# A change to a kernel

A Trainium2 kernel in raw Bass. Each change is traced through the code before it is run; then its result is given, and at the end why.

## The inputs

From the reference program:

~~~python
D_MODEL = 1024
BATCH = 1
SEQ = 256
DEPTH = 2
PLE_DIM = 256
HEAD_DIM = 64
DIFF_HEADS = 4
DSA_HEADS = 8
IDX_HEADS = 8
IDX_DIM = 64
TOPK_MAX = 256
N_GROUPS = 4
EXPERTS_PER_GROUP = 8
TOP_K_IN_GROUP = 2
D_EXPERT = 256
ROPE_THETA = 500000.0
ROT_DIM = HEAD_DIM // 4
Q_BLOCK = 128
LN_EPS = 1e-5
NEG_INF = -1e30
ALPHA = (2 * DEPTH) ** 0.25
BETA = (8 * DEPTH) ** -0.25
DIFF_WIDTH = DIFF_HEADS * 2 * HEAD_DIM
DSA_WIDTH = DSA_HEADS * HEAD_DIM
SPLIT_SIZES = (DIFF_WIDTH, DIFF_WIDTH, DIFF_WIDTH, DSA_WIDTH, DSA_WIDTH, DSA_WIDTH,
               IDX_HEADS * IDX_DIM, IDX_DIM, IDX_HEADS, D_MODEL, D_MODEL)
W_IN_COLS = sum(SPLIT_SIZES)
MLA_HEADS = 8
MLA_Q_RANK = 256
MLA_KV_RANK = 128
MLA_NOPE = 64
MLA_ROPE = 32
MLA_V = 64
MOBA_HEADS = 8
MOBA_HEAD_DIM = 64
MOBA_BLOCK = 256
MOBA_TOPK = 3
MOBA_Q_CHUNK = 32
RET_HEADS = 4
RET_QK_DIM = 64
RET_V_DIM = 128
RET_CHUNK = 128
RET_THETA = 10000.0
PARTIAL_ROPE_DIV = 4
ATTN_Q_BLOCK = 128
D_FF = 4 * D_MODEL
NORM_EPS = 1e-6
def setup_inputs(seed=0):
    out = dict(first_inputs(seed))
    for name, value in second_inputs(seed + 1).items():
        if name != "x":
            out[name + "_2"] = value
    return out
def setup_inputs(seed=0):
    import zlib
    import numpy as np
    out = dict(_drawn_inputs(seed))
    spreads = {}
    factors = {'diff_subln_g': 6.784,
     'b_route_group': 3.896,
     'b_route_expert': 4.376,
     'attn_norm_2': 2.962,
     'mla_q_norm_2': 8.0,
     'mla_kv_norm_2': 8.0,
     'ret_gn_w_2': 6.491,
     'ret_gn_b_2': 6.42,
     'final_norm_2': 7.451,
     'mlp_norm_2': 5.239}
    for name, (base, spread) in spreads.items():
        noise = np.random.default_rng([zlib.crc32(name.encode()), seed]).standard_normal(out[name].shape)
        drawn = base * np.exp(spread * noise) if base else spread * noise
        out[name] = __import__('jax').numpy.asarray(drawn.astype(out[name].dtype))
    for name, factor in factors.items():
        out[name] = (out[name] * factor).astype(out[name].dtype)
    return out
~~~

## The kernel

This version passes the check below. Parts that the changes do not touch are left out, as marked.

~~~python
import math
from contextlib import ExitStack
import numpy as np
import concourse.bass as bass
from concourse import mybir
F32 = mybir.dt.float32
F32R = mybir.dt.float32r
I32 = mybir.dt.int32
U32 = mybir.dt.uint32
ALU = mybir.AluOpType
ACT = mybir.ActivationFunctionType
AX = mybir.AxisListType
P = 128
S = 256
T = S // P
D = 1024
KD = D // P
DEPTH = 2
NG, EPG, NE, DE = 4, 8, 32, 256
NR = NG + NE
TOPK = 64
ALPHA = (2 * DEPTH) ** 0.25
LN_EPS = 1e-5
NORM_EPS = 1e-6
GN_EPS = 1e-5
NEG = -1e30
GONE = -3e38
MAGIC = 12582912.0
INDEX_STEPS = 8 + 1 + 2 * (TOPK // 8) + 2
ROUTE_ORDER, ROUTE_LATE, ROUTE_ACT = (*range(8), *range(10, 22), 26, 28), (8, 9, 22, 23, 24, 25, 27), (3, 14)
PARTS = [(0, 320), (320, 352), (672, 352)]
DFF = 4096
# ... lines 33 to 36 left out
IQ = 292
BLK = 2048
RING = 3
PAIRS = 3
CAP = 64
SLOTS = 2 * S
WORDS = DEPTH * (D * (W1["gb"] + D) + 2 * 512 * D + D * D + D * (NG + NE) + 256 * D + D * D + NE * 3 * D * DE
                 + D * (W2["g2"] + D) + 256 * 768 + P * 1024 + 3 * 512 * D + D * D + 2 * D * DFF)
def offsets(table):
    at, out = 0, {}
    for name, n in table:
        out[name] = (at, n)
        at += n
    return out, at
COLS = [(n, l, m) for l in range(DEPTH) for n, m in
# ... lines 52 to 54 left out
COL_AT, COL_N = offsets([((n, l), m) for n, l, m in COLS])
ROWS = [(n, l) for l in range(DEPTH) for n in ("ln1_g", "ln1_b", "ln2_g", "ln2_b", "small")] + [("final_norm_2", None)]
SMALL = ["b_route_group", "b_route_expert", "diff_lambda"]
C_TABLE = [("ident", 128), ("caus", 128), ("invf", 8), ("iota8", 8), ("nhalf", 8)]
# ... lines 59 to 62 left out
C_AT, C_N = offsets(C_TABLE)
# ... lines 64 to 66 left out
CX_AT = {n: (C_N + a, m) for at in (C1_AT, C2_AT) for n, (a, m) in at.items()} | C_AT
def width(spec):
    return sum(kt * (c1 - c0) for _, _, _, kt, c0, c1 in spec)
def pos_of(i):
    return ((i % 2) + 2 * (i // 4)) * 2 + (i // 2) % 2
class Step:
    def __init__(self, kind, **fields):
        self.kind = kind
        self.l = self.i = self.u = self.name = self.c = self.t = self.src = None
        for name, value in fields.items():
            object.__setattr__(self, name, value)
class Plan:
    def __init__(self, order):
        self.order = order
        self.steps, self.specs = [], []
        self.owner = []
        self.turns = 0
        self.fetched, self.split_no, self.split_block = [], {}, []
        self.buffers = [(f"ring{i}", None) for i in range(RING)]
        self.lent = {f"ring{i}" for i in range(RING)}
        self.spare, self.pace, self.lead, self.todo = [], 1, 0, []
        self.owners = {}
        self.held = {}
        self.limit = 3
    def add(self, kind, **fields):
        s = Step(kind, **fields)
        self.steps.append(s)
        return s
    def bank(self, owner):
        self.owner.append(owner)
        return len(self.owner) - 1
    def either(self):
        self.turns += 1
        return "act" if self.turns % 2 else "dve"
    def use(self, what, owner):
        self.owners.setdefault(what, []).append(owner)
        return len(self.owners[what]) - 1
    def now(self, what):
        return len(self.owners[what]) - 1
    def spread_out(self, n):
        for _ in range(min(n, len(self.spare))):
            kind, fields = self.spare.pop(0)
            self.add(kind, **fields)
    def no_more_than(self, n):
        self.spread_out(max(len(self.spare) - n, 0))
    def fill(self, n=1):
        for _ in range(min(n, len(self.todo))):
            self.todo.pop(0)()
    @staticmethod
    def is_raw(spec):
        return spec[0][0] == "w_exp_down"
    def lend(self, name, lender, at=0):
        self.lent.add(name)
        self.buffers.insert(at, (name, lender))
    def first(self, *names):
        self.buffers.sort(key=lambda b: b[0] not in names)
    def last_in(self, name):
        i = max((n for n, f in enumerate(self.fetched) if f == name), default=0)
        return i, self.is_raw(self.specs[i] if self.order is None else self.order[i])
    def recall(self, *names):
        self.lent.difference_update(names)
        self.buffers = [b for b in self.buffers if b[0] in self.lent]
    def give_back(self, i):
        name = self.fetched[i]
        if name in self.lent:
            self.buffers.append((name, i))
    def take(self, *spec):
        spec = list(spec)
        self.spread_out(self.lead)
        i = len(self.specs)
        self.specs.append(spec)
        order = self.order
        raw = self.is_raw(spec)
        ahead = [] if order is None else [j for j in range(i + 1, min(i + 4, len(order))) if not self.is_raw(order[j])][:min(2 + raw, self.limit)]
        for j in [i] + ahead:
            while len(self.fetched) <= j:
                n = len(self.fetched)
                name, before = self.buffers.pop(0)
                self.fetched.append(name)
                self.add("fetch", i=n, spec=spec if order is None else order[n], buffer=name, before=before)
            at = spec if order is None else order[j]
            if not self.is_raw(at) and j not in self.split_no:
                m = self.split_no[j] = len(self.split_block)
                self.split_block.append(j)
                self.add("split", i=j, m=m, n=width(at), buffer=self.fetched[j])
                self.give_back(j)
        self.spread_out(self.pace)
        return i
    def release(self, i):
        if self.is_raw(self.specs[i]):
            self.give_back(i)
    def wide(self, w, name, l, c, c0, n, src, owner="act", row=None, **fields):
        u = []
        def block(h):
            i = self.take((w, (l if row is None else row,), 4 * h, 4, c0, c0 + n))
            if h == 0:
                u.extend(self.bank(owner) for _ in range(T))
            self.add("wide", name=name, l=l, c=c, h=h, n=n, i=i, u=u, src=src, **fields)
            self.release(i)
        return [lambda: block(0), lambda: block(1)]
    def parts(self, l, c):
        u, (c0, n) = [], PARTS[c]
        names = [("w_ple_gate", c0, c0 + n)]
        if c == 0:
            names = [("w_route_group", 0, NG), ("w_route_expert", 0, NE)] + names
        def block(h):
            i = self.take(*((name, (l,), k, 1, a, b) for k in range(4 * h, 4 * h + 4) for name, a, b in names))
            if h == 0:
                u.extend(self.bank("act") for _ in range(T))
            self.add("wide", name="ple_gate", l=l, c=c, h=h, n=sum(b - a for _, a, b in names), i=i, u=u, src=("ln1", l))
            self.release(i)
            if c == 0 and h:
                self.add("router", l=l, u=u)
        return [lambda: block(0), lambda: block(1)]
    def columns(self, w, name, l, c0, n, src):
        for c in range(n // 512):
            for f in self.wide(w, name, l, c, c0 + 512 * c, 512, src):
                f()
    def turn(self, name, l, n, width_, **fields):
        for g in range(0, n, 4):
            owner = self.either()
            self.add("turn", name=name, l=l, g=g // 4, first=g, n=min(4, n - g), w=width_, owner=owner, u=self.bank(owner), **fields)
    def turn_split(self, name, l, n, at=0, **fields):
        pairs = range(2 * at, 2 * at + n, 2)
        if name not in ("ln1", "ln2", "o2"):
            for j in pairs:
                self.add("turn_split", name=name, l=l, j=j // 2, n=min(2, 2 * at + n - j), u=self.bank("dve"), **fields)
            return
        for a in range(0, len(pairs), 2):
            for j in pairs[a:a + 2]:
                self.add("turn_split", name=name, l=l, j=j // 2, n=2, u=self.bank("dve" if j // 2 % 2 else "act"), **fields)
            for j in pairs[a:a + 2]:
                self.add("shifted_split", name=name, l=l, j=j // 2, n=2, **fields)
    def gates(self, w, l, g, c0, src):
        use = self.use("GT", "dve")
        def block(j):
            i = self.take((w, (l,), 0, KD, c0 + 256 * j, c0 + 256 * (j + 1)))
            self.add("gate", l=l, g=g, c=j, i=i, u=self.bank("act"), src=src, use=use)
            self.release(i)
        return [lambda j=j: block(j) for j in range(4)]
    def branch(self, w, l, src, g, fa):
        gt, xt = self.now("GT"), self.now("XT")
        def block(h):
            i = self.take((w, (l,), 0, 4, 512 * h, 512 * (h + 1)))
            self.add("branch", l=l, src=src, g=g, c=h, i=i, u=[self.bank("dve"), self.bank("dve")], fa=fa, gt=gt, xt=xt)
            self.release(i)
        return [lambda h=h: block(h) for h in range(2)]
# ... lines 214 to 238 left out
    def turn_p(self, att, l, t, heads, p):
        nk = t + 1
        pt = self.use("PT", "pe")
        groups = 1 if att == "ret" or (att == "diff" and t == 0) else 2
        per = heads // groups * nk
        for g in range(groups):
            for first in range(0, per, 4):
                owner = "act" if att == "diff" else self.either()
                self.add("turn_p", name=att, l=l, t=t, g=g, first=g * per + first, n=min(4, per - first), owner=owner,
                         ends=g == groups - 1 and first + 4 >= per, u=self.bank(owner), p=p, pt=pt)
    def first_layer(self, l):
# ... lines 250 to 287 left out
        def diff_out():
            fa = self.use("FA", "pe")
            self.turn_split("oa", l, 4, o=self.now("O"), fa=fa)
            self.todo.extend(self.branch("w_branch_diff", l, "oa", "ga", fa))
            self.todo.extend(self.gates("w_in", l, "gb", W1["gb"], src))
# ... lines 293 to 305 left out
        fa = self.use("FA", "pe")
        self.add("merged", l=l, stage=1, last="ob", h=1, fa=fa)
        for c in range(2):
            for f in self.wide("w_out", "w_out", l, c, 512 * c, 512, ("merged", 1, l), owner="dve", fa=fa):
                f()
            if c == 0:
                self.add("load_p", l=l, xt=self.now("XT"))
        self.add("normed", name="ln1", l=l, n=D)
        i = self.take(("w_ple", (l,), 0, 2, 0, D))
        gt = self.use("GT", "pe")
        for c in range(4):
            self.add("ple", l=l, c=c, i=i, u=self.bank("act"), gt=gt)
        self.release(i)
        u = len(self.owner) - 4
        xt = self.use("XT", "pe")
        for c in range(2):
            self.add("ple_out", l=l, c=c, u=u + c, gt=gt)
        for j in range(2):
            self.turn_split("ln1", l, 4, at=2 * j, xt=xt)
            if j == 0:
                for c in range(2):
                    self.add("ple_out", l=l, c=2 + c, u=u + 2 + c, gt=gt)
        self.pace = 0
        blocks = [f for c in range(3) for f in self.parts(l, c)]
        xs = self.use("FA", "pe")
        for c, self.lead in enumerate((0, 0, 12, 18, 18, 0)):
            if c == 4:
                self.first("YA", "YB")
# ... lines 334 to 336 left out
            if c == 0:
                self.add("x_hi", l=l, fa=xs)
                self.add("x_lo", l=l)
            if c == 1:
                self.spare.extend(("route", dict(l=l, t=t, n=n)) for n in ROUTE_ORDER for t in range(T))
        self.pace, self.lead = 1, 0
        self.add("slots", l=l, p=self.use("P", "pe"))
        self.add("affine", name="ln1", l=l, scp=self.use("scp", "dve"))
        for k in range(KD):
            self.add("gather", l=l, c=k, u=self.bank("act"), owner="act", fa=xs)
            if k % 4 == 3:
                self.add("tokens_of", l=l, e=0, h=k // 4, u=len(self.owner))
            if k == 3:
# ... lines 350 to 395 left out
        self.limit = 3
# ... lines 397 to 401 left out
    def down(self, l, e):
        i = self.take(("w_exp_down", (l, e // EPG, e % EPG), 0, 2, 0, D))
        self.add("down", l=l, e=e, i=i, u=self.bank("act"), pt=self.now("PT"), gt=self.now("GT"))
        self.release(i)
# ... lines 406 to 436 left out
        def ret_gate(j):
            i = self.take((w, (l,), 0, KD, W2["rg"] + 256 * j, W2["rg"] + 256 * (j + 1)))
            self.add("ret_gate", l=l, c=j, i=i, u=self.bank("dve"), src=src)
            self.release(i)
# ... lines 441 to 446 left out
        def mla_out():
            fa = self.use("FA", "pe")
            self.turn_split("o0", l, 4, o=self.now("O"), fa=fa)
            self.todo.extend(self.branch("w_branch_mla_2", l, "o0", "g0", fa))
            self.todo.extend(self.gates(w, l, "g1", W2["g1"], src))
# ... lines 452 to 482 left out
        xt = self.use("XT", "pe")
# ... lines 484 to 510 left out
        self.turned, self.gathered = {}, {}
# ... lines 512 to 519 left out
class Signal:
    def __init__(self, sem, key, table, by=1):
        self.sem, self.key, self.table, self.by, self.n = sem, key, table, by, 0
        self.known = ("walked",) in table
    def inc(self, *names):
        self.n += self.by
        for name in names:
            self.table[self.key, name] = self.n
        return self.sem, self.by
    def at(self, name):
        if name[-1] == -1:
            return 0
        return self.table[self.key, name] if self.known else self.table.get((self.key, name), 1)
class Waiter:
    def __init__(self, eng):
        self.eng, self.passed = eng, {}
    def wait_ge(self, signal, *name):
        self.reach(signal, signal.at(name) if name else signal.n)
    def reach(self, signal, value):
        if self.passed.get(signal.key, 0) < value:
            self.eng.wait_ge(signal.sem, value)
            self.passed[signal.key] = value
def build(nc, plan, table, wts, rows, cols, consts, pos, x0, x0T, pT, out):
    ctx = ExitStack()
    with ctx:
        def sb(name, *shape, dt=F32):
            return ctx.enter_context(nc.sbuf_tensor(name, [P, *shape], dt))
        def signal(name, by=1):
            return Signal(ctx.enter_context(nc.semaphore(name)), name, table, by)
        pe_done, act_done, dve_done, pool_done = (signal(f"{n}_done") for n in ("pe", "act", "dve", "pool"))
# ... lines 550 to 557 left out
        X = sb("X", T, D)
        XT = [sb(f"XT{i}", KD, S, dt=F32R) for i in "hl"]
        FA = sb("FA", 4096, dt=F32R)
        WS = [[sb(f"WS{i}{j}", BLK, dt=F32R) for i in "hl"] for j in range(PAIRS)]
        A = sb("A", 36 * 256)
        STA = A[:, 0:2048]
        STB = A[:, 2048:5120]
        QKT = A[:, 5120:9216]
        V = sb("V", 4096)
        SC = sb("SC", 8, S)
        PT = sb("PT", 8, 2, P)
        O = sb("O", T, 512)
        GT = sb("GT", KD, S)
        H = sb("H", T, D)
        TMP = sb("TMP", 1024)
        TMP2 = sb("TMP2", 1536)
        ring = [sb(f"ring{i}", BLK) for i in range(RING)]
        OHT = sb("OHT", 1024, dt=F32R)
        PR = sb("PR", 256, dt=F32R)
        PICK = sb("PICK", 4 * len(ROWS), dt=F32R)
        PC = sb("PC", COL_N)
        CST = sb("CST", C_N + max(C1_N, C2_N))
        sm = sb("sm", 512)
        comb = A[:, 3 * BLK:3 * BLK + T * NE].rearrange("p (t e) -> p t e", t=T)
        OH = sb("OH", 2, T, NE)
        MK = sb("MK", T, NE)
        PS = sb("PS", T, NE)
        OFF = sb("OFF", NE)
# ... lines 586 to 592 left out
        RAW = TMP2[:, 1024:1280]
        prm = TMP[:, 512:512 + 292]
        VT = V[:, 0:3072].rearrange("p (t c) -> p t c", t=T)
        SRG = V[:, 3072:4096].rearrange("p (k s) -> p k s", k=4)
        SCF = SC[:, :, :].rearrange("p h s -> p (h s)")
        PTF = PT[:, :, :, :].rearrange("p h k q -> p (h k q)")
        HF = H[:, :, :].rearrange("p t d -> p (t d)")
        GTF = GT[:, :, :].rearrange("p k s -> p (k s)")
        MG = HF.rearrange("p (k s) -> p k s", k=KD)
        PW = GTF.rearrange("p (t d) -> p t d", t=T)
        MGS = [[FA[:, 2048 - 2048 * h + 1024 * i:3072 - 2048 * h + 1024 * i].rearrange("p (k s) -> p k s", k=4) for i in range(2)]
               for h in range(2)]
        OTS = [FA[:, i * 1024:(i + 1) * 1024].rearrange("p (k s) -> p k s", k=4) for i in range(2)]
        CTS = [FA[:, 2048 + i * 768:2048 + (i + 1) * 768].rearrange("p (k s) -> p k s", k=3) for i in range(2)]
        PTS = [x_[:, 0:2, :] for x_ in XT]
        UT = [FA[:, i * 2048:(i + 1) * 2048].rearrange("p (k s) -> p k s", k=KD) for i in range(2)]
        buffers = {"PT": PTF, "H": HF, "GT": GTF, "V0": V[:, 0:BLK], "V1": V[:, BLK:2 * BLK],
                   "YA": QKT[:, 0:BLK], "YB": QKT[:, BLK:2 * BLK]} | {f"ring{i}": ring[i][:, :] for i in range(RING)}
        scp = ctx.enter_context(nc.psum_tensor("scp", [P, 8, S], F32))
        bank = [ctx.enter_context(nc.psum_tensor(f"bank{i}", [P, 512], F32)) for i in range(4)]
        yv = scp[:, :, :].rearrange("p a s -> p (a s)").rearrange("p (t n) -> p t n", t=T)
        MIX_STATS = sm[:, 464:512].rearrange("p (t c) -> p t c", t=T)
        def const(name):
            a, n = CX_AT[name]
            return CST[:, a:a + n]
        def col(name, l, c):
            a, n = COL_AT[name, l]
            return PC[:, a + c:a + c + 1]
        def cs(n):
            return [const(f"{f}{n}").rearrange("p (t d) -> p t d", t=T) for f in "cs"]
        def half(v, i):
            return v[64 * (i % 2):64 * (i % 2) + 64, i // 2, :]
        def tm(u, n):
            return bank[u % 4][:, 0:T * n].rearrange("p (t n) -> p t n", t=T)
        def fm(u):
            return bank[u % 4][:, :].rearrange("p (m s) -> p m s", m=2)
        def cut(pair, *ix):
            return [p_[(slice(None), *ix)] for p_ in pair]
        def views(buf, spec):
            a, out_ = 0, []
            for _, _, _, kt, c0, c1 in spec:
                n = kt * (c1 - c0)
                out_.append(buf[:, a:a + n].rearrange("p (k n) -> p k n", k=kt))
                a += n
            return out_
        def halves(i):
            return [views(w, plan.specs[i])[0] for w in WS[plan.split_no[i] % PAIRS]]
        def freed(what, use):
            return done[plan.owners[what][use]]
        def emptied(u):
            return done[plan.owner[u]]
        ident = const("ident")
        IST = STB[:, 0:T * 640].rearrange("p (t c) -> p t c", t=T)
        IW = sm[:, 104:104 + 16].rearrange("p (t h) -> p t h", t=T)
        SST = STA.rearrange("p (t c) -> p t c", t=T)
        DST = STB[:, 0:2048].rearrange("p (t c) -> p t c", t=T)
        MST = SST
        CS = QKT[:, 0:T * 416].rearrange("p (t c) -> p t c", t=T)
        QS = STB[:, 0:1536].rearrange("p (t c) -> p t c", t=T)
        KS = STB[:, 1536:3072].rearrange("p (t c) -> p t c", t=T)
        KS4 = KS.rearrange("p t (h d) -> p t h d", h=8)
        RST = STB[:, 0:1024].rearrange("p (t c) -> p t c", t=T)
        IT = QKT[:, 0:5 * S].rearrange("p (k s) -> p k s", k=5)
        ST = QKT[:, 0:8 * S].rearrange("p (k s) -> p k s", k=8)
        DT = QKT[:, 8 * S:16 * S].rearrange("p (k s) -> p k s", k=8)
        QT = QKT[0:96, 0:8 * S].rearrange("p (k s) -> p k s", k=8)
        KT = QKT[0:96, 8 * S:16 * S].rearrange("p (k s) -> p k s", k=8)
        MT = QKT[:, 0:8 * S].rearrange("p (k s) -> p k s", k=8)
        RT = QKT[:, 8 * S:12 * S].rearrange("p (k s) -> p k s", k=4)
        XR = A[:, 5120:7168].rearrange("p (k s) -> p k s", k=KD)
        RC, RS = ropeb[:, 0], ropeb[:, 1]
        XG = A[:, 0:KD * (SLOTS + CAP)].rearrange("p (k s) -> p k s", k=KD)
        YC = A[:, KD * (SLOTS + CAP):2 * KD * (SLOTS + CAP)].rearrange("p (k s) -> p k s", k=KD)
        def ys_of(s, n):
            pair = (FA[:, 0:2048], FA[:, 2048:4096]) if n else [w[:, :] for w in WS[s.m % PAIRS]]
            return [v.rearrange("p (j d) -> p j d", j=4) for v in pair]
        G = OHT[:, :].rearrange("p (t s) -> p t s", t=T)
        CT = OHT[:, :].rearrange("p (j q) -> p j q", j=4)
        XS = [FA[:, i * 2048:(i + 1) * 2048].rearrange("p (t d) -> p t d", t=T) for i in range(2)]
        XE = [FA[:, i * 1024:(i + 1) * 1024].rearrange("p (k s) -> p k s", k=KD) for i in range(2)]
        SE = [SCF[:, 1024 + i * 512:1536 + i * 512] for i in range(2)]
        HT = [TMP[:, i * P:(i + 1) * P].rearrange("p (f s) -> p f s", f=2) for i in range(2)]
        GU = [TMP[:, 256 + i * 256:512 + i * 256].rearrange("p (g f s) -> p g f s", g=2, f=2) for i in range(2)]
        WSL = rt[:, 24:28]
        RL = [PTF[:, 0:8 * P].rearrange("p (h s) -> p h s", h=8), SC]
        OB = [O[:, t, :].rearrange("p (h d) -> p h d", h=4) for t in range(T)]
# ... lines 679 to 688 left out
        ROUTE = [{n: sm[:, b0 + a:b0 + a + m] for n, a, m in (
# ... lines 690 to 695 left out
        STAGED = {"sq": SST, "dq": DST[:, :, 0:512], "dk": DST[:, :, 512:1024],
                  "dv": VT[:, :, 512:1024], "sv": VT[:, :, 0:512], "cq": CS, "mq": MST[:, :, 0:512], "mk": MST[:, :, 512:1024],
                  "mv": VT[:, :, 512:1024], "rv": VT[:, :, 1024:1536], "rq": RST}
        TURNED = {"IT": (IST, IT), "ST": (SST, ST), "DT": (DST, DT), "QT": (QS, QT), "KT": (KS, KT), "MT": (MST, MT), "RT": (RST, RT)}
        HEADS = {"idx": (8, lambda i: half(IT, i), lambda i: IT[64 * (i % 2):64 * (i % 2) + 64, 4, :]),
# ... lines 701 to 705 left out
        PROBS = {"diff": (4, P, lambda i: SC[:, pos_of(2 * i), :], lambda i, k: VT[:, k, 512 + i * P:512 + (i + 1) * P]),
# ... lines 707 to 710 left out
        SCALE = {"diff": 0.125, "dsa": 0.125, "mla": 96 ** -0.5, "moba": 0.125}
        SPLIT = {"oa": (OTS, lambda t, c: O[:, t, c * P:(c + 1) * P]), "ob": (OTS, lambda t, c: O[:, t, c * P:(c + 1) * P]),
# ... lines 713 to 716 left out
        SCALED = {"oa": lambda l, c: col("diff_subln_g", l, 0), "attn": lambda l, c: col("attn_norm_2", l, c),
                  "mlp": lambda l, c: col("mlp_norm_2", l, c),
                  "ct": lambda l, c: col("mla_q_norm_2", l, c) if c < 2 else col("mla_kv_norm_2", l, 0)}
        SHIFTED = {"ln1": (lambda l, c: col("ln1_g", l, c), lambda l, c: col("ln1_b", l, c)),
                   "ln2": (lambda l, c: col("ln2_g", l, c), lambda l, c: col("ln2_b", l, c)),
                   "o2": (lambda l, c: col("ret_gn_w_2", l, c), lambda l, c: col("ret_gn_b_2", l, c))}
        NORMED = {"ln1": (X, H, LN_EPS, False, 64, 2), "ln2": (X, H, LN_EPS, False, 64, 2),
# ... lines 724 to 727 left out
        ROPE = {"iq": (IST.rearrange("p t (h d) -> p t h d", d=64), 10, 0, 8),
# ... lines 729 to 734 left out
        ROPE_CS = {"iq": (RC, RS), "sq": (RC, RS), "dq": (RC, RS), "kr": cs(32), "qs": cs(32), "mq": cs(16), "rq": cs(64)}
        CTF = OHT[:, :]
        IOTA = TMP2[:, 512:1024]
        def turn_dst(s):
            f = CTF if s.name == "CT" else TURNED[s.name][1].rearrange("p k s -> p (k s)")
            return f[:, s.first * P:(s.first + s.n) * P]
        def fa_free_or_xt(eng, s):
            what, use = ("XT", s.xt) if SPLIT[s.name][0] is XT else ("FA", s.fa)
            eng.wait_ge(freed(what, use - 1), what, use - 1)
        READY = {"IT": ("rope", "iq"), "ST": ("rope", "sq"), "DT": ("rope", "dq"), "QT": ("rope", "qs"), "KT": ("k_pe",),
                 "MT": ("rope", "mq"), "RT": ("scale_r",)}
        ROPED = {"iq": ("ik", 0), "sq": ("sq", 3), "dq": ("dk", 1), "kr": ("cq", 1), "qs": ("q_up", 2), "mq": ("mk", 1), "rq": ("rq", 1)}
        SCORED = {"idx": ["IT"], "diff": ["DT"], "dsa": ["ST"], "mla": ["QT", "KT"], "moba": ["MT"], "ret": ["RT"]}
        OUT_OF = {"oa": "diff", "ob": "dsa", "o0": "mla", "o1": "moba", "o2": "ret"}
        VALUES = {"diff": ("dv", 1), "dsa": ("sv", 1), "mla": ("kv_up", 3), "moba": ("mv", 1), "ret": ("rv", 1)}
        over = [{n: signal(f"over{l}_{n}") for n in ("pe", "dve", "act", "pool")} for l in range(DEPTH)]
        over_in = [[signal(f"over{l}_in{i}", 16) for i in range(3)] for l in range(DEPTH)]
        XA = V[:, KD * S:2 * KD * S].rearrange("p (k s) -> p k s", k=KD)
        TG = V[:, 0:T * D].rearrange("p (t d) -> p t d", t=T)
        OW = [A[:, i * BLK:(i + 1) * BLK] for i in range(3)]
        SG = [SCF[:, i * 512:(i + 1) * 512].rearrange("p (m s) -> p m s", m=2) for i in range(2)]
        HG = [SCF[:, 1024 + i * 512:1024 + (i + 1) * 512].rearrange("p (m s) -> p m s", m=2) for i in range(2)]
        CB = [O[:, i, 0:S] for i in range(2)]
        OVER_BANK = [("dve", "dve", "act")[n % 3] for n in range(3 * NE)]
        def overflow_pool(e, l, yes):
            with e.If(yes > 0):
                pool = Waiter(e)
                for i in range(3 * NE):
# ... lines 763 to 765 left out
                    if i >= 3:
                        pool.wait_ge(over[l]["pe"], "read", i - 3)
                    there = over_in[l][i % 3]
                    e.dma_start(OW[i % 3], src).then_inc(*there.inc(("block", i)))
# ... lines 770 to 773 left out
        def overflow_tensor(e, l, yes):
            with e.If(yes > 0):
                pe, o_pe = Waiter(e), over[l]["pe"]
                def free(n):
                    if n >= 4:
                        pe.wait_ge(over[l][OVER_BANK[n - 4]], "bank", n - 4)
                for x in range(NE):
                    for j in range(2):
# ... lines 782 to 787 left out
                        for m in range(2):
                            for k in range(KD):
                                last = nc.tensor.matmul(fm(n)[:, m, :], w[k // 4][:, k % 4, j, m * P:(m + 1) * P], XA[:, k, :],
                                                        start=k == 0, stop=k == KD - 1)
                        last.then_inc(*o_pe.inc(("bank", n), *([("read", n - 1), ("read", n)] if j else [])))
                    n = 3 * x + 2
                    pe.wait_ge(over[l]["dve"], "weights", l)
# ... lines 795 to 802 left out
                    for k in range(2):
                        for t in range(T):
                            for h in range(2):
                                last = nc.tensor.matmul(yv[:, t, h * 512:(h + 1) * 512], HG[x % 2][:, k, t * P:(t + 1) * P],
                                                        w[:, k, h * 512:(h + 1) * 512], start=x == 0 and k == 0,
                                                        stop=x == NE - 1 and k == 1)
                    last.then_inc(*o_pe.inc(("read", n), ("down", x)))
                pe.wait_ge(over[l]["dve"], "end", l)
        def overflow_scalar(e, l, yes):
            with e.If(yes > 0):
                act, o_act = Waiter(e), over[l]["act"]
                for x in range(NE):
                    act.wait_ge(over[l]["pe"], "bank", 3 * x)
                    if x >= 2:
                        act.wait_ge(over[l]["pe"], "down", x - 2)
                    nc.scalar.activation(SG[x % 2], fm(3 * x), ACT.Tanh, scale=0.5).then_inc(*o_act.inc(("SG", x)))
                    act.wait_ge(over[l]["pe"], "bank", 3 * x + 2)
                    nc.scalar.copy(CB[x % 2], bank[(3 * x + 2) % 4][:, 0:S]).then_inc(*o_act.inc(("bank", 3 * x + 2), ("CB", x)))
                act.wait_ge(over[l]["dve"], "end", l)
        def overflow_vector(e, l, yes):
            with e.If(yes > 0):
                dve, o_dve = Waiter(e), over[l]["dve"]
                nc.vector.tensor_tensor(XA, XT[0][:, :, :].bitcast(F32), XT[1][:, :, :].bitcast(F32), ALU.add).then_inc(
                    *o_dve.inc(("x", l)))
                for t in range(T):
# ... lines 828 to 834 left out
                    nc.vector.scalar_tensor_tensor(sg, sg, 1.0, g, ALU.add, ALU.mult).then_inc(*o_dve.inc(("bank", 3 * x)))
                    dve.wait_ge(over[l]["pe"], "bank", 3 * x + 1)
                    dve.wait_ge(o_dve)
                    nc.vector.scalar_tensor_tensor(sg, sg, 0.5, u_, ALU.mult, ALU.mult).then_inc(*o_dve.inc(("bank", 3 * x + 1)))
# ... lines 839 to 888 left out
            def mm(dst, lhsT, rhs, start, stop):
                return nc.tensor.matmul(dst, lhsT, rhs, start=start, stop=stop)
            def mm3(dst, l_, r_, start, stop):
                mm(dst, l_[0], r_[0], start, False)
                mm(dst, l_[0], r_[1], False, False)
                return mm(dst, l_[1], r_[0], False, stop)
            def spread(dst, name, l, c0, n):
                pe.wait_ge(dve_done, "rows")
                for c in range(c0, c0 + n, 256):
                    r, w = 4 * ROWS.index((name, l)) + c // 256, min(256, c0 + n - c)
                    last = mm(dst[:, c - c0:c - c0 + w], PICK[:, r:r + 1].broadcast_to([P, P]), PR[:, 0:w], True, True)
                return last
            def bank_free(u):
                if u >= 4:
                    pe.wait_ge(emptied(u - 4), "bank", u - 4)
            def scp_free(use):
                if use:
                    pe.wait_ge(freed("scp", use - 1), "scp", use - 1)
            def turned(name, l):
                for u in plan.turned[name, l]:
                    pe.wait_ge(emptied(u), "bank", u)
# ... lines 910 to 1167 left out
        def blocks_free(m):
            return plan.split_block[m - PAIRS] if m >= PAIRS else None
        @block.vector
        def vector_program(e):
# ... lines 1172 to 1198 left out
            def add_y(what, l, t, n, *names):
                x_ = X[:, t, n * 512:(n + 1) * 512]
                nc.vector.tensor_tensor(x_, x_, yv[:, t, n * 512:(n + 1) * 512], ALU.add).then_inc(*dve_done.inc(*names))
                dve.wait_ge(dve_done)
                nc.vector.bn_stats(MIX_STATS[:, t, n * 6:n * 6 + 6], x_).then_inc(*dve_done.inc(("added", what, l, n, t)))
# ... lines 1204 to 1208 left out
            for s in plan.steps:
# ... lines 1210 to 1313 left out
                    nc.vector.tensor_copy(prm, bank[u % 4][:, 0:292]).then_inc(*dve_done.inc(("bank", u)))
# ... lines 1315 to 1389 left out
                elif s.kind == "turn" and s.owner == "dve":
# ... lines 1391 to 1393 left out
                    if s.name == "CT":
                        dve.wait_ge(pe_done, "turned", "CT", l, 1)
                    if s.name == "QT":
                        dve.wait_ge(dve_done, "k_pe", l)
                    nc.vector.tensor_copy(dst, bank[u % 4][0:w, 0:s.n * P]).then_inc(*dve_done.inc(("bank", u)))
                elif s.kind == "turn_p" and s.owner == "dve":
                    dve.wait_ge(pe_done, "bank", u)
                    dve.wait_ge(freed("PT", s.pt - 1), "PT", s.pt - 1)
                    nc.vector.tensor_copy(PTF[:, s.first * P:(s.first + s.n) * P], bank[u % 4][:, 0:s.n * P]).then_inc(
                        *dve_done.inc(("bank", u)))
                elif s.kind == "weighted":
                    dve.wait_ge(pe_done, "bank", u)
                    dve.wait_ge(freed("O", s.o - 1), "O", s.o - 1)
                    if s.name in ("diff", "ret"):
                        ob = OB[t]
                        nc.vector.tensor_copy(ob, bank[u % 4][:, :].rearrange("p (h d) -> p h d", h=4)).then_inc(*dve_done.inc(("bank", u)))
# ... lines 1410 to 1430 left out
                elif s.kind in ("turn_split", "shifted_split"):
                    hi, lo = (v[:, 2 * s.j:2 * s.j + s.n, :] for v in SPLIT[s.name][0])
                    names = [(s.name, l, s.j)] + ([("x", l + 1, s.j)] if s.name == "ln2" else [])
                    if s.name in SHIFTED:
                        scale, bias = SHIFTED[s.name]
                        Y = (TMP, TMP2)[s.j % 2][:, 0:s.n * S]
# ... lines 1437 to 1493 left out
                elif s.kind == "load_p":
                    pr = TMP2[:, 0:512].rearrange("p (k s) -> p k s", k=2)
                    dve.wait_ge(act_done, "p", l)
                    nc.vector.tensor_tensor(PTS[1], pr, PTS[0].bitcast(F32), ALU.subtract).then_inc(*lo_done.inc(("p", l)))
                elif s.kind == "normed":
                    src, dst, eps, rms, base, nch = NORMED[s.name]
# ... lines 1500 to 1536 left out
                elif s.kind == "route":
# ... lines 1538 to 1562 left out
                    elif n in (7, 20, 21):
                        at, dst = {7: (0, r_["oh"]), 20: (0, r_["h1"]), 21: (1, r_["h2"])}[n]
                        nc.vector.tensor_scalar(dst, const("iota8"), r_["fi"][:, at:at + 1], None, ALU.is_equal).then_inc(*dve_done.inc(name))
                    elif n == 8:
                        nc.vector.reciprocal(r_["gz"], r_["gz"]).then_inc(*dve_done.inc(name))
# ... lines 1568 to 1611 left out
                    nc.vector.tensor_copy(OFF[:, :], b[:, 96:128]).then_inc(*dve_done.inc(("bank", u)))
                    dve.wait_ge(dve_done)
                    nc.vector.tensor_copy(offi[:, :], OFF[:, :]).then_inc(*dve_done.inc(("offsets", l)))
                elif s.kind == "slots":
# ... lines 1616 to 1622 left out
                        nc.vector.tensor_tensor(part[:, c], OH[:, c], PS[:, :, :], ALU.mult).then_inc(*dve_done.inc())
                    dve.wait_ge(dve_done)
                    nc.vector.tensor_reduce(slot, part, AX.X, ALU.add).then_inc(*dve_done.inc(("slots", l)))
                    dve.wait_ge(dve_done)
                    for t in range(T):
                        dve.wait_ge(freed("P", s.p - 1), "P", s.p - 1)
                        nc.vector.tensor_scalar(G[:, t, :], iota, slot[:, 0, t:t + 1], None, ALU.is_equal).then_inc(*dve_done.inc())
                        dve.wait_ge(dve_done)
                        nc.vector.scalar_tensor_tensor(G[:, t, :], iota, slot[:, 1, t:t + 1], G[:, t, :], ALU.is_equal, ALU.add).then_inc(
                            *dve_done.inc(("G", l)))
                elif s.kind == "kept":
                    part = TMP2[:, 128:256].rearrange("p (c t e) -> p c t e", c=2, t=T)
                    off = OFF[:, :].unsqueeze(1).broadcast_to([P, T, NE])
# ... lines 1636 to 1663 left out
                    nc.vector.tensor_reduce(v.rearrange("p g f s -> p (g f) s"), both, AX.X, ALU.add).then_inc(*dve_done.inc(("bank", u), ("folded", l, s.e)))
# ... lines 1665 to 1670 left out
                    nc.vector.tensor_copy(WSL, bank[u % 4][:, 0:4]).then_inc(*dve_done.inc(("bank", u), ("slot_weights", l)))
# ... lines 1672 to 1676 left out
                elif s.kind == "weight":
                    cw, iota = TMP2[:, 0:512], IOTA
                    dve.wait_ge(freed("O", s.o - 1), "O", s.o - 1)
                    dve.wait_ge(dve_done, "vo", l)
                    if t or s.c:
# ... lines 1682 to 1693 left out
                elif s.kind == "scatter":
                    for n in range(2):
                        for t in range(T):
                            dve.wait_ge(pe_done, "scatter", l, n, t)
                            dve.wait_ge(dve_done, "embedded", l, t)
                            add_y("moe", l, t, n, *([("scp", s.scp)] if n and t else []))
# ... lines 1700 to 1737 left out
        def scalar_program(e):
            act = Waiter(e)
            first = {}
            def fa_free(fa):
                act.wait_ge(freed("FA", fa - 1), "FA", fa - 1)
            e.dma_start(XR[:, 0:4, :], x0T[:, 0:4, :]).then_inc(*xt_in[0].inc(("all",)))
            e.dma_start(CST[:, 0:C_N], consts[0:P * C_N].rearrange("(p n) -> p n", p=P)).then_inc(*cst_in.inc(("all",)))
            e.dma_start(posi[:, :], pos).then_inc(*pos_in.inc(("all",)))
            for h in range(2):
                act.wait_ge(xt_in[h], "all")
                nc.scalar.copy(XT[0][:, 4 * h:4 * h + 4, :], XR[:, 4 * h:4 * h + 4, :]).then_inc(*act_done.inc(("x0", h)))
            for s in plan.steps:
                l, i, u, t = s.l, s.i, s.u, s.t
                if s.kind == "split":
                    hi = WS[s.m % PAIRS][0]
                    for k in range(2):
                        c = slice(k * (s.n // 2), s.n // 2 if k == 0 else s.n)
                        act.wait_ge(landed[s.buffer], "block", i)
                        if blocks_free(s.m) is not None:
                            act.wait_ge(pe_done, "read", blocks_free(s.m))
                        nc.scalar.copy(hi[:, c], buffers[s.buffer][:, c]).then_inc(*hi_done.inc(("half", i, k)))
                elif s.kind == "wide" and s.name == "ple_gate" and s.h:
# ... lines 1760 to 1793 left out
                elif s.kind == "relu":
                    kl = P * (t + 1)
                    what = ("PT", "P")[t]
                    act.wait_ge(pe_done, "scores", "idx", l, t, 1)
                    act.wait_ge(freed(what, s.rl - 1), what, s.rl - 1)
                    nc.scalar.activation(RL[t][:, :, 0:kl], scp[:, :, 0:kl], ACT.Relu, scale=0.125).then_inc(
                        *act_done.inc(("relu", l, t), ("scp", s.scp)))
                elif s.kind == "soft":
                    kl = P * (t + 1)
                    for g in range(2):
                        act.wait_ge(dve_done, "nb", s.name, l, t, g)
                        act.wait_ge(freed("P", s.p - 1), "P", s.p - 1)
                        for h in range(4 * g, 4 * g + 4):
                            ins = nc.scalar.activation(SC[:, h, 0:kl], scp[:, h, 0:kl], ACT.Exp, bias=nb[t][:, h:h + 1],
                                                       scale=SCALE[s.name], accum_out=zs[t][:, h:h + 1])
                        ins.then_inc(*act_done.inc(("exp", s.name, l, t, g), *([("scp", s.scp)] if g else [])))
                elif s.kind == "turn" and s.owner == "act":
                    w = s.w
                    act.wait_ge(pe_done, "bank", u)
                    if s.name == "CT":
                        act.wait_ge(pe_done, "turned", "CT", l, 1)
                    if s.name == "QT":
                        act.wait_ge(dve_done, "k_pe", l)
                    nc.scalar.copy(turn_dst(s), bank[u % 4][0:w, 0:s.n * P]).then_inc(*act_done.inc(("bank", u)))
                elif s.kind == "turn_p" and s.owner == "act":
                    act.wait_ge(pe_done, "bank", u)
                    act.wait_ge(freed("PT", s.pt - 1), "PT", s.pt - 1)
                    nc.scalar.copy(PTF[:, s.first * P:(s.first + s.n) * P], bank[u % 4][:, 0:s.n * P]).then_inc(*act_done.inc(("bank", u)))
                elif s.kind in ("turn_split", "shifted_split"):
                    hi = SPLIT[s.name][0][0][:, 2 * s.j:2 * s.j + s.n, :]
                    name = (s.name, l, s.j)
                    if s.name in SHIFTED:
                        scale, bias = SHIFTED[s.name]
                        Y = (TMP, TMP2)[s.j % 2][:, 0:s.n * S]
# ... lines 1828 to 1858 left out
                elif s.kind == "gate":
                    act.wait_ge(pe_done, "bank", u)
                    act.wait_ge(freed("GT", s.use - 1), "GT", s.use - 1)
                    nc.scalar.activation(GT[:, 2 * s.c:2 * s.c + 2, :], fm(u), ACT.Tanh, scale=0.5).then_inc(
                        *act_done.inc(("bank", u), ("gate", s.g, l, s.c)))
                elif s.kind == "merged":
                    for j in (2 * s.h, 2 * s.h + 1):
                        act.wait_ge(dve_done, "branch", s.last, l, j)
                        if s.h:
                            fa_free(s.fa)
                        nc.scalar.copy(MGS[s.h][0][:, 2 * (j % 2):2 * (j % 2) + 2, :], MG[:, 2 * j:2 * j + 2, :]).then_inc(
                            *act_done.inc(("merged", s.stage, l, j)))
                elif s.kind == "load_p":
                    act.wait_ge(p_in[l], "all")
                    act.wait_ge(freed("XT", s.xt), "XT", s.xt)
                    nc.scalar.copy(PTS[0], TMP2[:, 0:512].rearrange("p (k s) -> p k s", k=2)).then_inc(*act_done.inc(("p", l)))
                elif s.kind == "normed":
                    src, dst, _, rms, base, _ = NORMED[s.name]
                    var, shift = sm[:, base + 3:base + 4], sm[:, 120 + base % 2:121 + base % 2]
                    step = min(s.n, 512)
                    for c in range(s.n // step):
# ... lines 1880 to 1886 left out
                elif s.kind == "ple_out":
                    act.wait_ge(pe_done, "bank", u)
                    act.wait_ge(freed("GT", s.gt - 1), "GT", s.gt - 1)
                    nc.scalar.copy(PW[:, :, s.c * 256:(s.c + 1) * 256], tm(u, 256)).then_inc(*act_done.inc(("bank", u), ("ple", l, s.c)))
                elif s.kind == "route" and s.n in ROUTE_ACT:
                    r_, name = ROUTE[t], ("route", l, t, s.n)
# ... lines 1893 to 1926 left out
                elif s.kind == "x_hi":
                    fa_free(s.fa)
                    act.wait_ge(dve_done, "normed", "ln1", l, 1)
                    for t in range(T):
                        nc.scalar.copy(XS[0][:, t, :], H[:, t, :]).then_inc(*act_done.inc(("xs", l, t)))
                elif s.kind == "turn_ys":
                    act.wait_ge(pe_done, "bank", u)
                    act.wait_ge(dve_done, "slot_weights", l)
                    if s.n == 0:
                        act.wait_ge(pe_done, "read", blocks_free(s.m))
                    nc.scalar.activation(ys_of(s, s.n)[0][:, s.j, :], bank[u % 4][:, :], ACT.Copy, scale=WSL[:, s.j:s.j + 1]).then_inc(
                        *act_done.inc(("YS", l, s.n, s.j)))
                elif s.kind == "down":
                    act.wait_ge(pe_done, "bank", u)
                    act.wait_ge(pool_done, "YC0", l)
                    for block_, raw in plan.held["Y", l]:
                        if raw:
                            act.wait_ge(pe_done, "read", block_)
                        else:
                            act.wait_ge(lo_done, "block", block_)
# ... lines 1947 to 1983 left out
        def gpsimd_program(e):
            pool = Waiter(e)
            def power(groups, base, name):
                var = sm[:, base:base + 2 * groups].rearrange("p (g c) -> p g c", c=2)[:, :, 1]
                pool.wait_ge(cst_in, "all")
                pool.wait_ge(dve_done, "var", *name)
                nc.gpsimd.tensor_tensor(var, var, const("nhalf")[:, 0:groups], ALU.pow).then_inc(*pool_done.inc(("pow", *name)))
            for s in plan.steps:
# ... lines 1992 to 2019 left out
                elif s.kind == "embedded" and s.c == 0:
                    pool.wait_ge(dve_done, "affine", "ln1", l, 1)
                    nc.gpsimd.tensor_scalar(X[:, t, :], X[:, t, :], ALPHA, None, ALU.mult).then_inc(*pool_done.inc(("scaled", l, t)))
                elif s.kind == "overflow":
# ... lines 2024 to 2042 left out
    at = np.arange(S, dtype=np.float64)[:, None]
    ret = np.concatenate([gamma ** at, gamma ** -at * 0.125], 1)
    c["ret"] = ret.reshape(T, P, 8).transpose(1, 0, 2).reshape(P, -1)
    def inv(dim, theta):
        return (np.float32(1.0) / (np.float32(theta) ** (np.arange(0, dim, 2, dtype=np.float32) / np.float32(dim)))).astype(np.float32)
# ... lines 2048 to 2060 left out
def kernel(**inputs):
# ... lines 2062 to 2079 left out
    def program(table):
        nc = _bacc.Bacc("TRN2", target_bir_lowering=False, num_devices=1, dynamic_dma_scratch_size=1024)
        args = {n: nc.dram_tensor(n, v.shape, _mybir.dt.from_np(v.dtype), kind="ExternalInput").ap() for n, v in arrays.items()}
        out = nc.dram_tensor("out", (T, P, D), _mybir.dt.float32, kind="ExternalOutput").ap()
        build(nc, plan, table, out=out, **args)
        return nc
# ... lines 2086 to 2090 left out
    at = 0
# ... lines 2092 to 2103 left out
~~~

## The check

Each version is built for the chip and then run in the instruction-level simulator with its race detector on. The run must end, and the outputs must be finite and agree with the reference within bounds. A version can fail by a data race, a semaphore race, a deadlock, NaN or inf, wrong values, a read of memory that it has not written, or a refusal by the build. The simulator fills memory that was never written with NaN and refuses most reads of bytes that still belong to an earlier tile.

## Change 1, to the kernel above

~~~diff
--- before.py
+++ after.py
@@ -193,10 +193,15 @@
                 self.add("turn_split", name=name, l=l, j=j // 2, n=min(2, 2 * at + n - j), u=self.bank("dve"), **fields)
             return
         for a in range(0, len(pairs), 2):
-            for j in pairs[a:a + 2]:
-                self.add("turn_split", name=name, l=l, j=j // 2, n=2, u=self.bank("dve" if j // 2 % 2 else "act"), **fields)
-            for j in pairs[a:a + 2]:
-                self.add("shifted_split", name=name, l=l, j=j // 2, n=2, **fields)
+            for f in self.turn_steps(name, l, 4, at=pairs[a] // 2, **fields):
+                f()
+    def turn_steps(self, name, l, n, at=0, **fields):
+        pairs = range(2 * at, 2 * at + n, 2)
+        def turned(j):
+            self.add("turn_split", name=name, l=l, j=j // 2, n=2, u=self.bank("dve" if j // 2 % 2 else "act"), **fields)
+        def split(j):
+            self.add("shifted_split", name=name, l=l, j=j // 2, n=2, **fields)
+        return [lambda f=f, j=j: f(j) for f in (turned, split) for j in pairs]
     def gates(self, w, l, g, c0, src):
         use = self.use("GT", "dve")
         def block(j):
@@ -311,20 +316,34 @@
             if c == 0:
                 self.add("load_p", l=l, xt=self.now("XT"))
         self.add("normed", name="ln1", l=l, n=D)
+        self.limit = 0
         i = self.take(("w_ple", (l,), 0, 2, 0, D))
-        gt = self.use("GT", "pe")
-        for c in range(4):
-            self.add("ple", l=l, c=c, i=i, u=self.bank("act"), gt=gt)
+        self.limit = 3
+        gt, u = self.use("GT", "pe"), []
+        def ple(c):
+            u.append(self.bank("act"))
+            self.add("ple", l=l, c=c, i=i, u=u[c], gt=gt)
+        def ple_out(c):
+            self.add("ple_out", l=l, c=c, u=u[c], gt=gt)
+        for c in range(3):
+            ple(c)
+        xt = self.use("XT", "pe")
+        ple_out(0)
+        ple_out(1)
+        t0 = self.turn_steps("ln1", l, 4, xt=xt)
+        for f in t0[0:2]:
+            f()
+        ple(3)
         self.release(i)
-        u = len(self.owner) - 4
-        xt = self.use("XT", "pe")
-        for c in range(2):
-            self.add("ple_out", l=l, c=c, u=u + c, gt=gt)
-        for j in range(2):
-            self.turn_split("ln1", l, 4, at=2 * j, xt=xt)
-            if j == 0:
-                for c in range(2):
-                    self.add("ple_out", l=l, c=2 + c, u=u + 2 + c, gt=gt)
+        ple_out(2)
+        for f in t0[2:4]:
+            f()
+        t1 = self.turn_steps("ln1", l, 4, at=2, xt=xt)
+        for f in t1[0:2]:
+            f()
+        ple_out(3)
+        for f in t1[2:4]:
+            f()
         self.pace = 0
         blocks = [f for c in range(3) for f in self.parts(l, c)]
         xs = self.use("FA", "pe")
~~~

### Trace

1. The diff, in order.
 - Hunk 1: `turn_split` for ln1, ln2 and o2 now calls a new `turn_steps`, which returns closures for `turn_split` and `shifted_split` steps. It touches bank numbers, TMP/TMP2, and the destination pairs XT or FA.
 - Hunk 2a: `self.limit = 0` around the take of `w_ple`. It touches the split order, WS pairs and buffers.
 - Hunk 2b: `ple(c)` and `ple_out(c)` closures, with u kept in a list.
 - Hunk 2c: the order becomes ple 0,1,2; the XT use; ple_out 0,1; turn_split 0,1; ple 3; ple_out 2; shifted 0,1; turn_split 2,3; ple_out 3; shifted 2,3. It touches the four PSUM banks, PW (GT), XT, TMP and TMP2.

2. Does `turn_steps` reproduce the old list? For n=8, at=0, `pairs` is 0,2,4,6. a=0 gives at=0 and inner pairs 0,2, so s.j is 0,1. a=2 gives `pairs[2] // 2` = 2 and inner pairs range(4,8,2) = 4,6, so s.j is 2,3. For n=4 only a=0 runs. The comprehension yields turned(0), turned(2), split(0), split(2), the old order, and f and j are bound as defaults. `self.bank(...)` runs when the closure is called, so numbers follow step order. ln2 and o2 are unchanged.

3. The limit. `[:min(2 + raw, self.limit)]` with 0 gives no blocks ahead. Take i then fetches and splits only i, if that was not done by an earlier take. The next take, i+1, may split i+1, i+2 and i+3. Split numbers run m+1, m+2, m+3, and m+3 waits for `"read", blocks_free(s.m)`, which is block i. The read of i ends with ple 3. All ple steps are in the plan before that split, so the wait points backward and no cycle arises. Reads of WS by ple 3 stay protected, provided the PE "read" increment falls at c=3; that line is left out. Buffers are returned at the split as before, and `release(i)` does nothing for a block that is not raw.

4. Bank numbers, with b the first. ple 0,1,2 take b, b+1, b+2. turn_split 0 takes b+3 (act) and turn_split 1 takes b+4 (dve). ple 3 takes b+5, turn_split 2 b+6, turn_split 3 b+7. Does each `bank_free` meet an earlier evacuation?
 - b+4 needs b, emptied by ple_out 0, earlier in the Scalar list.
 - b+5 needs b+1, emptied by ple_out 1, earlier too.
 - b+6 needs b+2, from ple_out 2, which sits before turn_split 2.
 - b+7 needs b+3, from turn_split 0 on act, earlier.
 - b+8 needs b+4, from turn_split 1 on dve; b+9 needs b+5, from ple_out 3, which precedes the parts blocks.
 Owners agree: ple is "act" and `ple_out` copies on Scalar with `("bank", u)`. Every wait points to an earlier step, so no deadlock over banks.

5. TMP and TMP2. `Y = (TMP, TMP2)[s.j % 2]`. turn_split 2 reuses TMP after shifted 0, and turn_split 3 reuses TMP2 after shifted 1. In the new order both shifted steps still precede both turns. ple_out does not touch either buffer. The exact waits are in the omitted parts, but their relative order is unchanged.

6. PW. ple_out c writes columns 256c to 256c+255 of PW, all under `freed("GT", s.gt - 1)`. gt is still taken once. The columns are disjoint, and `("ple", l, c)` is still incremented for each c. ple_out 3 is now between turn_split 3 and shifted 2, still before any embedding step. That is in order.

7. What does ple 3 read? load_p writes `PTS[0]` and `PTS[1]`, and `PTS = [x_[:, 0:2, :] for x_ in XT]`. So the p operand of every ple matmul is XT[0][:, 0:2, :] and XT[1][:, 0:2, :]. The ple matmul lines are left out, but no other place receives the high and low halves of p: load_p signals ("p", l) and the ple block has kt=2, matching the two k slices of PTS.

8. What writes those bytes next? turn_split and shifted_split for ln1 carry `xt`, and `fa_free_or_xt` picks XT when `SPLIT[s.name][0] is XT`. Their destination is `v[:, 2 * s.j:2 * s.j + s.n, :]`. For s.j=0, n=2 this is slices 0:2, exactly PTS. Scalar writes hi and Vector writes lo, so both halves of p are overwritten by shifted_split 0.

9. Which wait holds shifted_split 0 behind ple 3? First candidate: `freed("XT", xt-1)`. load_p has `xt=self.now("XT")`, say n, and waits for `"XT", n`. The new use is n+1, so the split waits for `"XT", n` as well. That value must be reached before load_p writes p at all, hence before any ple runs. If a ple incremented that name, load_p would wait on its own successor. This wait therefore cannot cover ple 3.

10. Second candidate: the transposes. The PE list was ple 0,1,2,3, turn 0, turn 1. Shifted 0 depends on the turn's `"bank"` value, and the Trainium skill's TensorE page states that MATMULs start and complete in program order. A completed turn 0 thus implied that all four ples had read p. Now the PE list is ple 0,1,2, turn 0, turn 1, ple 3. A completed turn 0 or turn 1 says nothing about ple 3.

11. Third candidate: ple_out 2, just before shifted 0 on Scalar. It waits for `pe_done, "bank", u` with u = b+2, which is ple 2, again earlier than ple 3. ple_out 3, the first step that waits for b+5, comes after shifted 0,1 and after turn_split 2,3. On Vector, no printed step between load_p and shifted 0 waits for b+5; its wait for turn 1's bank b+4 is one too early.

12. Could shifted 0 be late merely in time? ple 3 waits for ple_out 1 and for the weight halves, both met early, and Scalar has turn 0 and ple_out 2 in between. That may keep values right in practice, but it is timing and not order. A happens-before detector sees a PE read of XT slices 0:2 and Scalar and Vector writes of them with nothing between. Shifted 1 writes slices 2:4, which ple does not read. The omitted shifted_split lines could hold an extra wait; none shown names ple.

13. Weighing: the numbering, PSUM banks, TMP, PW and WS moves close. The open one is ple 3's read of PTS against the ln1 split of j=0, whose only printed protection was PE order, removed by moving ple 3 behind the two transposes. It occurs in every run, in layer 0 first. Wrong values would need the write really to land first, which is less likely. The forecast is a data race on XT, with doubt only for waits in unseen lines.

Verdict before the run: it fails with a data race (chance of passing: 17 in 100).

### Result

The version failed with a data race.

~~~text
RaceCondition: Single-core race (core 0)
WRITE(XTh) without proper synchronization with prior op READ(XTh) which is PE instruction #1282, but this WRITE is only synchronized with PE instructions through #1276.
Prior Instruction I-2253 :  PE Matmult out=[dt.float32@bank2_set:[[512, 128], [1, 256]]] in=[dt.float32r@WSl2_set+768:[[2048, 128], [1, 256]], dt.float32r@XTh_set:[[2048, 128], [1, 128]]] start_tensor_calc=False stop_tensor_calc=False tile_size=(128, 128) tile_position=(0, 0) 
Current Instruction I-22259 : ACT TensorCopy wait:S[act_done]>=73 out=[dt.float32r@XTh_set:[[2048, 128], [1, 512]]] in=[dt.float32@TMP_set:[[1024, 128], [1, 512]]]  update:S[act_done]++1
~~~

## Trying a fix

Step 10 found it, with steps 8 and 11. I-2253 reads XTh slice 0 with WSl+768, so it is ple 3, PE #1282; the ACT copy I-22259 is shifted 0, covered only through #1276. Waiting in ple_out 3 before that copy supplies the order and keeps ple 3 late.

~~~diff
--- before.py
+++ after.py
@@ -337,4 +337,5 @@
         self.release(i)
         ple_out(2)
+        ple_out(3)
         for f in t0[2:4]:
             f()
@@ -342,5 +343,4 @@
         for f in t1[0:2]:
             f()
-        ple_out(3)
         for f in t1[2:4]:
             f()
~~~

Scalar now waits for ple 3's bank b+5 before it writes the high half; the Vector low write likely waits for that high half, on a left-out line. ple 3 needs only b+1, emptied by ple_out 1, so no cycle appears, and every later bank is emptied no later in the list. PW columns stay disjoint. The remaining risk is a low-half wait that does not follow Scalar, or a hidden fault in the changed split order. Chance of passing: 86 in 100.

The patched version passed the check.

The run confirms that Scalar's wait in `ple_out(3)` ahead of shifted 0 cures the race; the patched version was not run on a chip. That Vector's low write follows the high half was a guess at a left-out line. The forecast's "every later bank is emptied no later in the list" is false: b+6 and b+7 come one step later. Given up is any overlap of ple 3 with Scalar's shifted 0 and 1.

## Why change 1 failed

The rule comes from the message: a write must be ordered after the prior read, on whichever engine the read ran. Before the change all four ples stood ahead of turn 0 on PE, so the split's wait for that turn covered their reads of `PTS`. `ple_out` 0 and 1 also waited for ple 0 and ple 1 ahead of shifted 0, but no printed wait there named ple 2 or ple 3.

On a chip nothing orders the two engines either. The Trainium skill's big-picture page calls unsynchronised access to the same memory a real hazard, so wrong p values are possible; not run.

The trace in hindsight. The trace's forecast was right. Steps 7 to 11 decided it, and they hold. The result settles the doubt of step 12 about an extra wait for ple 3 in the left-out `shifted_split` lines: the reported Scalar write has none. Step 7 inferred the ple operand without its matmul lines; the message's `XTh` operand confirms it for the high half. Step 3 left the place of PE's "read" increment open, and neither run speaks of it directly. The race on the low half, named in steps 8 and 11, is not in the message; the patched version passed with both `PTS` halves still in XT, so the check found that write ordered too.

To carry over. When an instruction is moved behind others on its engine, check every write elsewhere that relied on a semaphore of those others to cover the moved instruction's reads: some wait must still order the write after them. Here a matmul moved behind the transposes whose result lands in its own operand buffer.
